# Retuning which feed-forward units also carry a step of the down-projection weight sums

A Trainium2 kernel in Tile, reviewed for correctness before it was run.

## The reference

~~~python
import math
import jax, jax.numpy as jnp
from jax import lax
import numpy as np
D_MODEL = 1024
BATCH = 1
SEQ = 512
DEPTH = 2
N_MIXERS = 2
N_POOL_LAYERS = (DEPTH + 1) // 2
N_ATTN_LAYERS = DEPTH // 2
ALPHA = (2.0 * DEPTH) ** 0.25
BETA = (8.0 * DEPTH) ** -0.25
LN_EPS = 1e-5
POOL_WINDOWS = (2, 4, 8, 16)
N_GROUPS = len(POOL_WINDOWS)
GROUP_W = D_MODEL // N_GROUPS
HEAD_DIM = 64
N_HEADS = D_MODEL // (2 * HEAD_DIM)
V_DIM = 2 * HEAD_DIM
D_ATTN = N_HEADS * V_DIM
Q_BLOCK = 128
NUM_BUCKETS = 32
MAX_EXACT = NUM_BUCKETS // 2
MAX_DISTANCE = 128
D_FF = ((int(math.ceil(8 * D_MODEL / 3)) + 255) // 256) * 256
kernel_name = "hybrid_pool_diffattn_deepnorm"
def _layernorm(x, g, b):
    xf = x.astype(jnp.float32)
    mu = jnp.mean(xf, axis=-1, keepdims=True)
    var = jnp.mean(jnp.square(xf - mu), axis=-1, keepdims=True)
    y = (xf - mu) * lax.rsqrt(var + LN_EPS)
    return (y * g.astype(jnp.float32) + b.astype(jnp.float32)).astype(x.dtype)
def _multiscale_pool(x, w, scale):
    B, S, D = x.shape
    xg = x.astype(jnp.float32).reshape(B, S, N_GROUPS, GROUP_W)
    cs = jnp.pad(jnp.cumsum(xg, axis=1), ((0, 0), (1, 0), (0, 0), (0, 0)))
    t = jnp.arange(S)
    pooled = []
    for g, win in enumerate(POOL_WINDOWS):
        hi = cs[:, 1:, g]
        lo = jnp.pad(cs[:, :S + 1 - win, g], ((0, 0), (win - 1, 0), (0, 0)))
        cnt = jnp.minimum(t + 1, win).astype(jnp.float32)[None, :, None]
        pooled.append((hi - lo) / cnt)
    pooled = jnp.stack(pooled, axis=2)
    mixed = jnp.einsum('bsgc,gcd->bsgd', pooled - xg, w.astype(jnp.float32))
    return (mixed.reshape(B, S, D) * scale.astype(jnp.float32)).astype(x.dtype)
def _rel_bucket(rel):
    n = jnp.maximum(rel, 0)
    is_small = n < MAX_EXACT
    nf = jnp.maximum(n, 1).astype(jnp.float32)
    large = MAX_EXACT + (jnp.log(nf / MAX_EXACT) / math.log(MAX_DISTANCE / MAX_EXACT)
                         * (NUM_BUCKETS - MAX_EXACT)).astype(jnp.int32)
    large = jnp.minimum(large, NUM_BUCKETS - 1)
    return jnp.where(is_small, n, large)
def _diff_attention(x, w_qkv, w_o, lam_p, subln_g, rel_table, lambda_init):
    B, S, D = x.shape
    qkv = x @ w_qkv
    q, k, v = jnp.split(qkv, 3, axis=-1)
    q = q.reshape(B, S, N_HEADS, 2, HEAD_DIM).transpose(0, 2, 3, 1, 4)
    k = k.reshape(B, S, N_HEADS, 2, HEAD_DIM).transpose(0, 2, 3, 1, 4)
    v = v.reshape(B, S, N_HEADS, V_DIM).transpose(0, 2, 1, 3)
    lp = lam_p.astype(jnp.float32)
    lam = (jnp.exp(jnp.sum(lp[0] * lp[1])) - jnp.exp(jnp.sum(lp[2] * lp[3])) + lambda_init)
    sm_scale = HEAD_DIM ** -0.5
    outs = []
    for qb in range(S // Q_BLOCK):
        q0 = qb * Q_BLOCK
        kend = q0 + Q_BLOCK
        s = jnp.einsum('bhcqd,bhckd->bhcqk', q[:, :, :, q0:kend], k[:, :, :, :kend]).astype(jnp.float32) * sm_scale
        rel = (q0 + jnp.arange(Q_BLOCK))[:, None] - jnp.arange(kend)[None, :]
        bias = rel_table[_rel_bucket(rel)].astype(jnp.float32).transpose(2, 0, 1)
        s = jnp.where(rel >= 0, s + bias[None, :, None], -jnp.inf)
        p = jax.nn.softmax(s, axis=-1)
        a = p[:, :, 0] - lam * p[:, :, 1]
        outs.append(jnp.einsum('bhqk,bhkv->bhqv', a.astype(v.dtype), v[:, :, :kend]))
    o = jnp.concatenate(outs, axis=2).astype(jnp.float32)
    o = o * lax.rsqrt(jnp.mean(jnp.square(o), axis=-1, keepdims=True) + LN_EPS)
    o = o * subln_g.astype(jnp.float32) * (1.0 - lambda_init)
    o = o.transpose(0, 2, 1, 3).reshape(B, S, D_ATTN).astype(x.dtype)
    return o @ w_o
def _swiglu(x, w_gate, w_up, w_down):
    return (jax.nn.silu(x @ w_gate) * (x @ w_up)) @ w_down
def setup_inputs(seed: int = 0) -> dict:
    key = jax.random.key(seed)
    ks = jax.random.split(key, 20)
    f32 = jnp.float32
    nrm = lambda k, s: jax.random.normal(k, s, f32)
    x = nrm(ks[0], (BATCH, SEQ, D_MODEL))
    pool_w = nrm(ks[1], (N_POOL_LAYERS, N_GROUPS, GROUP_W, GROUP_W)) * (GROUP_W ** -0.5) * BETA
    pool_scale = 1.0 + 0.02 * nrm(ks[2], (N_POOL_LAYERS, D_MODEL))
    w_qk = nrm(ks[3], (N_ATTN_LAYERS, D_MODEL, 2 * D_ATTN)) * (D_MODEL ** -0.5)
    w_v = nrm(ks[4], (N_ATTN_LAYERS, D_MODEL, D_ATTN)) * (D_MODEL ** -0.5) * BETA
    w_qkv = jnp.concatenate([w_qk, w_v], axis=-1)
    w_o = nrm(ks[5], (N_ATTN_LAYERS, D_ATTN, D_MODEL)) * (D_ATTN ** -0.5) * BETA
    lam_p = 0.1 * nrm(ks[6], (N_ATTN_LAYERS, 4, HEAD_DIM))
    subln_g = 1.0 + 0.02 * nrm(ks[7], (N_ATTN_LAYERS, V_DIM))
    rel_table = 0.5 * nrm(ks[8], (NUM_BUCKETS, N_HEADS))
    w_gate = nrm(ks[9], (DEPTH, D_MODEL, D_FF)) * (D_MODEL ** -0.5) * BETA
    w_up = nrm(ks[10], (DEPTH, D_MODEL, D_FF)) * (D_MODEL ** -0.5) * BETA
    w_down = nrm(ks[11], (DEPTH, D_FF, D_MODEL)) * (D_FF ** -0.5) * BETA
    ln_mix_g = 1.0 + 0.02 * nrm(ks[12], (DEPTH, D_MODEL))
    ln_mix_b = 0.02 * nrm(ks[13], (DEPTH, D_MODEL))
    ln_ffn_g = 1.0 + 0.02 * nrm(ks[14], (DEPTH, D_MODEL))
    ln_ffn_b = 0.02 * nrm(ks[15], (DEPTH, D_MODEL))
    return {"x": x, "pool_w": pool_w, "pool_scale": pool_scale, "w_qkv": w_qkv, "w_o": w_o,
            "lam_p": lam_p, "subln_g": subln_g, "rel_table": rel_table, "w_gate": w_gate,
            "w_up": w_up, "w_down": w_down, "ln_mix_g": ln_mix_g, "ln_mix_b": ln_mix_b,
            "ln_ffn_g": ln_ffn_g, "ln_ffn_b": ln_ffn_b}
def reference(x, pool_w, pool_scale, w_qkv, w_o, lam_p, subln_g, rel_table, w_gate,
              w_up, w_down, ln_mix_g, ln_mix_b, ln_ffn_g, ln_ffn_b):
    for i in range(DEPTH):
        j = i // N_MIXERS
        if i % N_MIXERS == 0:
            h = _multiscale_pool(x, pool_w[j], pool_scale[j])
        else:
            lambda_init = 0.8 - 0.6 * math.exp(-0.3 * i)
            h = _diff_attention(x, w_qkv[j], w_o[j], lam_p[j], subln_g[j], rel_table, lambda_init)
        x = _layernorm(ALPHA * x + h, ln_mix_g[i], ln_mix_b[i])
        x = _layernorm(ALPHA * x + _swiglu(x, w_gate[i], w_up[i], w_down[i]), ln_ffn_g[i], ln_ffn_b[i])
    return x
_drawn_inputs = setup_inputs
def setup_inputs(seed=0):
    import zlib
    import numpy as np
    out = dict(_drawn_inputs(seed))
    spreads = {}
    factors = {'pool_scale': 8.0, 'subln_g': 8.0}
    for name, (base, spread) in spreads.items():
        noise = np.random.default_rng([zlib.crc32(name.encode()), seed]).standard_normal(out[name].shape)
        drawn = base * np.exp(spread * noise) if base else spread * noise
        out[name] = __import__('jax').numpy.asarray(drawn.astype(out[name].dtype))
    for name, factor in factors.items():
        out[name] = (out[name] * factor).astype(out[name].dtype)
    return out
~~~

## The kernel before

This version passed the check below.

Parts that the change does not touch are left out, as marked.

~~~python
import math
from contextlib import ExitStack
import ml_dtypes
import numpy as np
import concourse.bass as bass
import concourse.tile as tile
from concourse import mybir
from concourse._compat import with_exitstack
from concourse.masks import make_identity
F32 = mybir.dt.float32
F32R = mybir.dt.float32r
BF16 = mybir.dt.bfloat16
AF = mybir.ActivationFunctionType
ALU = mybir.AluOpType
P = 128
S = 512
D = 1024
FF = 2816
DEPTH = 2
KB = D // P
SB = S // P
FB = FF // P
HEADS = 8
HD = 64
WINDOWS = (2, 4, 8, 16)
GW = D // 4
ALPHA = (2.0 * DEPTH) ** 0.25
EPS = 1e-5
LAMBDA_INIT = 0.8 - 0.6 * math.exp(-0.3 * 1)
NUM_BUCKETS = 32
MAX_EXACT = 16
MAX_DISTANCE = 128
MASKED = -1.0e30
LINE = 640
NEAR = 512
BAND = 144
OFF = [0, 128, 384, 768]
AOFF = [896, 256, 640, 0]
AW = 1408
NSC = 1280
WBUFS = 6
RAWS = 5
HALF = FB // 2
DOWN = ("P1", "Q5", "P6", "Q3", "P7", "P2", "Q4")
SPLIT = (3, 4, 5, 6, 7, 8, 9, 10)
EARLY = (1, 0)
PRE = SPLIT[:2]
SUMS = 1
NO_SUMS = (3, 3, 10)
SPARED = {2: 6}
ORDER = "f0 f1 f2 f3 p3 f4 p4 f5 p5 p6 p7 p8 p9 p10".split()
def units(layer):
    todo = [(u[0], int(u[1:])) for u in ORDER]
    return [u for u in todo if u[0] == "p" or u[1] >= EARLY[layer]]
def lookahead(k, p):
    return 4 if k in PRE else 6
AFFINE = {("P6", 2): (0, 1), ("P6", 3): (1, 1), ("Q3", 1): (2, 0), ("Q3", 2): (3, 0)}
GATE = ("P1", "Q5", "P6", "Q3", "P7", "P2", "Q4")
BEGUN = ("P6", "Q5", "P7", "Q3", "Q4")
PAIRS = [(0, 2), (2, 2), (4, 2), (6, 2), (8, 2), (10, 1)]
@with_exitstack
def trunk(ctx, tc, x, wall, pscale, lam_p, subln, table, lng, lnb, band, first, onehot, out):
    nc = tc.nc
    keep = ctx.enter_context(tc.tile_pool(name="keep", bufs=1))
    ps = ctx.enter_context(tc.tile_pool(name="ps", bufs=8, space=bass.MemoryType.PSUM))
    dram = ctx.enter_context(tc.tile_pool(name="dram", bufs=1, space=bass.MemoryType.DRAM))
    def bank(name):
        return ps.tile([P, 512], F32, tag="bank", name=name)
    xt = keep.tile([P, 2, 2, KB, 256], F32R, name="xt")
    def region(name):
        return keep.tile([P, 8192], F32R, tag="region", name=name)
    pooled = region("pooled").rearrange("p (i k t) -> p i k t", i=2, k=KB)
    ph, pl = pooled[:, 0], pooled[:, 1]
    def weight_pair(name):
        return tuple(
            keep.tile([P, 1024], F32R, tag=f"w{q}", name=f"{name}{q}", bufs=WBUFS) for q in "hl"
        )
    first_pair = weight_pair("pw0")
    res = keep.tile([P, SB, D], F32, name="res")
    def load_x(s):
        for d in range(2):
            c = slice(d * 512, (d + 1) * 512)
            nc.sync.dma_start(out=res[:, s, c], in_=x[s * P : (s + 1) * P, c])
    parts = {}
    raws = {}
    fetched = [0]
    divided = [0]
    attn = 2 + 3 * FB
    vrow = {c: attn + 2 * c for c in range(4)}
    qrow = attn + 8
    def rows_of_ffn(layer, c):
        g = list(range(c, c + 2 * EARLY[layer]))
        g += [c + 4 * k + i for k in PRE for i in (0, 3)]
        for kind, i in units(layer):
            g += [c + 2 * i + j for j in range(2)] if kind == "f" else [c + 4 * i + j for j in range(4)]
        return g + list(range(c + 2 * FB, c + 3 * FB))
    order_of_rows = (
        [vrow[0], vrow[0] + 1, vrow[3], vrow[3] + 1, qrow, qrow + 1, vrow[0], vrow[0] + 1]
        + [qrow + 2, qrow + 3, vrow[2], vrow[2] + 1]
        + list(range(qrow + 4, qrow + 2 * HEADS))
    )
    rows_of_wall = [0, 1] + rows_of_ffn(0, 2)
    attn = len(rows_of_wall)
    rows_of_wall += order_of_rows + list(range(qrow + 2 * HEADS, qrow + 3 * HEADS))
    rows_of_wall += rows_of_ffn(1, qrow + 3 * HEADS)
    total = len(rows_of_wall)
    added = {attn + 6 + r: vrow[1] + r for r in range(2)}
    by_dma = {attn + c for c in (9, *range(12, 24))}
    def fetch(upto):
        while fetched[0] < min(upto, total):
            c = fetched[0]
            raws[c] = keep.tile([P, 1024], F32, tag="raw", name=f"raw{c}", bufs=RAWS)
            nc.sync.dma_start(out=raws[c], in_=wall[rows_of_wall[c]])
            if c in added:
                nc.gpsimd.dma_start(out=raws[c], in_=wall[added[c]], accum_op=ALU.add)
            fetched[0] += 1
    def split(dst_h, dst_l, src, scale=1.0, low=None):
        if scale != 1.0:
            nc.scalar.mul(dst_h, src, scale)
            nc.vector.scalar_tensor_tensor(
                dst_l, src, scale, dst_h.bitcast(F32), op0=ALU.mult, op1=ALU.subtract
            )
        else:
            nc.scalar.copy(dst_h, src)
            (low or nc.vector).tensor_tensor(dst_l, src, dst_h.bitcast(F32), op=ALU.subtract)
    def ready(upto, low=None):
        while divided[0] < min(upto, total):
            c = divided[0]
            fetch(c + RAWS)
            h, l = weight_pair(f"w{c}")
            raw = raws.pop(c)
            if c in by_dma:
                nc.scalar.copy(h, raw)
                nc.scalar.mul(l, raw, -1.0)
                nc.gpsimd.dma_start(
                    out=l, in_=wall[rows_of_wall[c]].bitcast(F32R), accum_op=ALU.add
                )
            else:
                split(h, l, raw, low=low)
            parts[c] = (h, l)
            divided[0] += 1
    def weights(c):
        ready(c + 1)
        return parts[c]
    def mm3(acc, a, b, start, stop):
        (ah, al), (bh, bl) = a, b
        nc.tensor.matmul(acc, ah, bh, start=start, stop=False)
        nc.tensor.matmul(acc, ah, bl, start=False, stop=False)
        nc.tensor.matmul(acc, al, bh, start=False, stop=stop)
    ident = keep.tile([P, P], F32, name="ident")
    make_identity(nc, ident)
    mhalf = keep.tile([P, 1], F32, name="mhalf")
    nc.gpsimd.memset(mhalf, -0.5)
    eps_t = keep.tile([P, 1], F32, name="eps_t")
    nc.gpsimd.memset(eps_t, EPS)
    gT = keep.tile([P, 2 * DEPTH, KB], F32, name="gT")
    bT = keep.tile([P, 2 * DEPTH, KB], F32, name="bT")
    def x_at(k, lo, hi):
        if hi - lo > 256:
            return tuple(xt[:, :, i, k, :] for i in range(2))
        a = lo // 256
        return tuple(xt[:, a, i, k, lo - 256 * a : hi - 256 * a] for i in range(2))
    def wide(acc, lo, hi):
        return acc.rearrange("p (a b) -> p a b", a=2) if hi - lo > 256 else acc[:, lo:hi]
    gbs = {}
    def load_gb(n):
        gb = keep.tile([P, 2, D], F32, tag="gb", name=f"gb{n}")
        nc.sync.dma_start(out=gb[:, 0, :], in_=lng[n : n + 1, :].broadcast_to([P, D]))
        nc.sync.dma_start(out=gb[:, 1, :], in_=lnb[n : n + 1, :].broadcast_to([P, D]))
        gbs[n] = gb
    def residual(s, d, acc, scale=ALPHA):
        z = res[:, s, d * 512 : (d + 1) * 512]
        nc.vector.scalar_tensor_tensor(z, z, scale, acc, op0=ALU.mult, op1=ALU.add)
    stats = {}
    def stat(n, s, d):
        if (n, s) not in stats:
            stats[n, s] = keep.tile([P, 2, 6], F32, tag="st", name=f"st{n}_{s}", bufs=4)
        nc.vector.bn_stats(stats[n, s][:, d, :], res[:, s, d * 512 : (d + 1) * 512])
    scales = {}
    def spread_of(n, s):
        mv = keep.tile([P, 2], F32, tag="mv", name=f"mv{n}_{s}", bufs=2)
        nc.vector.bn_aggr(mv, stats.pop((n, s)))
        rs = keep.tile([P, 1], F32, tag="rs", name=f"rs{n}_{s}", bufs=2)
        nc.vector.tensor_scalar(rs, mv[:, 1:2], scalar1=EPS, scalar2=None, op0=ALU.add)
        nc.gpsimd.tensor_tensor(rs, rs, mhalf, op=ALU.pow)
        scales[n, s] = (mv, rs)
    def norm(n, s, done=None):
        if (n, s) not in scales:
            spread_of(n, s)
        mv, rs = scales.pop((n, s))
        z = res[:, s, :]
        if not done:
            nc.vector.tensor_scalar(
                z, z, scalar1=mv[:, 0:1], scalar2=rs, op0=ALU.subtract, op1=ALU.mult
            )
            return
        gb = gbs[n]
        halves = [slice(d * 512, (d + 1) * 512) for d in range(2)]
        for c in halves:
            nc.vector.scalar_tensor_tensor(
                z[:, c], z[:, c], mv[:, 0:1], gb[:, 0, c], op0=ALU.subtract, op1=ALU.mult
            )
        for c in halves:
            nc.vector.scalar_tensor_tensor(
                z[:, c], z[:, c], rs, gb[:, 1, c], op0=ALU.mult, op1=ALU.add
            )
            done(s, c)
    def affine(n, s, d=None):
        c = slice(0, D) if d is None else slice(d * 512, (d + 1) * 512)
        z = res[:, s, c]
        gb = gbs[n]
        nc.vector.tensor_tensor(z, z, gb[:, 0, c], op=ALU.mult)
        nc.vector.tensor_tensor(z, z, gb[:, 1, c], op=ALU.add)
    turns = {}
    def transposed(n, s):
        turns[n, s] = [bank(f"pt{n}_{s}_{i}") for i in range(2)]
        for kk in range(KB):
            nc.tensor.transpose(
                turns[n, s][kk // 4][:, kk % 4 * P : (kk % 4 + 1) * P],
                res[:, s, kk * P : (kk + 1) * P],
                ident,
            )
    def turned(n, s, kept=None):
        for i, pt in enumerate(turns.pop((n, s))):
            if kept:
                y = kept[i][:, :, s % 2 * P : (s % 2 + 1) * P]
            else:
                y = keep.tile([P, 4, P], F32, tag="y", name=f"y{n}_{s}_{i}", bufs=2)
            for k in range(4):
                kk = 4 * i + k
                nc.scalar.activation(
                    y[:, k, :],
                    pt[:, k * P : (k + 1) * P],
                    AF.Identity,
                    bias=bT[:, n, kk : kk + 1],
                    scale=gT[:, n, kk : kk + 1],
                )
            o = (s % 2) * P
            split(*(xt[:, s // 2, j, 4 * i : 4 * i + 4, o : o + P] for j in range(2)), y)
    def turned_apart(n, s):
        o = (s % 2) * P
        pts = turns.pop((n, s))
        ys = [
            keep.tile([P, 4, P], F32, tag="y", name=f"y{n}_{s}_{i}", bufs=2) for i in range(2)
        ]
        hs, ls = (
            [xt[:, s // 2, j, 4 * i : 4 * i + 4, o : o + P] for i in range(2)] for j in range(2)
        )
        def affine_of(i, k):
# ... lines 250 to 272 left out
    def tall_step(step):
        if step == 0:
            talls.append(keep.tile([P, 2, D], F32, tag="gb", name="tall"))
# ... lines 276 to 278 left out
    lines = dram.tile([HEADS, LINE], F32, name="lines")
    ctx.enter_context(tc.manual_schedule())
    with tc.tile_pool(name="pool", bufs=1) as pp:
        bnd = pp.tile([P, 4, BAND], BF16, name="bnd")
        nc.scalar.dma_start(out=bnd, in_=band)
        load_x(0)
        d0 = pp.tile([16, 4, 16], F32, name="d0")
        nc.scalar.dma_start(out=d0, in_=first)
        scrow = pp.tile([1, D], F32, name="scrow")
# ... lines 288 to 294 left out
        tb = pp.tile([33, HEADS], F32, name="tb")
        nc.gpsimd.memset(tb, MASKED)
        nc.sync.dma_start(out=tb[:32, :], in_=table)
        oh_ = pp.tile([33, NEAR], F32, name="oh_")
# ... lines 299 to 301 left out
        fh = pp.tile([P, 4, 256], F32R, name="fh")
        bh = pp.tile([P, 4, 512], F32R, name="bh")
        fl = pp.tile([P, 4, 256], F32R, name="fl")
# ... lines 305 to 315 left out
        one = pp.tile([1, P], F32R, name="one")
        nc.gpsimd.memset(one.bitcast(F32), 1.0)
        sch = pp.tile([1, D], F32R, name="sch")
        scl = pp.tile([1, D], F32R, name="scl")
# ... lines 320 to 436 left out
        tbh = pp.tile([33, HEADS], F32R, name="tbh")
        tbl = pp.tile([33, HEADS], F32R, name="tbl")
        ohr = pp.tile([33, NEAR], F32R, name="ohr")
        line = pp.tile([HEADS, LINE], F32, name="line")
        far = pp.tile([HEADS, 1], F32, name="far")
# ... lines 442 to 476 left out
    ROWS = [slice(k, k + n) for k, n in PAIRS]
    def ffn(layer, late):
# ... lines 479 to 485 left out
        with tc.tile_pool(name=f"ffn{layer}", bufs=1) as fp:
            hid = fp.tile([P, FB, S], F32, name=f"hid{layer}")
            xs = region(f"xs{layer}").rearrange("p (m i k t) -> p m i k t", m=4, i=2, k=4)
            order = [k + j * HALF for k in range(HALF) for j in range(2)]
            tsum = dram.tile([4, len(PAIRS), P, 1024], F32, name=f"tsum{layer}")
            ssum = dram.tile([P, 2, 2, HALF, 256], F32, name=f"ssum{layer}")
# ... lines 492 to 499 left out
            def fetch_item(j):
                p, i = items[j]
                w = 512 * PAIRS[i][1]
                t = keep.tile([P, 1024], F32, tag="raw", name=f"r{layer}_{j}", bufs=RAWS)[:, :w]
# ... lines 504 to 618 left out
            def gated(f, pg, pu):
                sg = keep.tile([P, S], F32, tag="y", name=f"sg{layer}_{f}", bufs=2)
# ... lines 621 to 661 left out
            def load_terms(k):
# ... lines 663 to 671 left out
                else:
                    t = keep.tile([P, 2, 2, 512], F32, tag="gb", name=f"b{layer}_{k}")
# ... lines 674 to 696 left out
            def sum_hidden(k):
                first, second = hid[:, k, :256], hid[:, k, 256:]
                a12, a22 = hid[:, k + HALF, :256], hid[:, k + HALF, 256:]
                u = fp.tile([P, 2, 256], F32, tag="u", name=f"u{layer}_{k}", bufs=1)
                v = fp.tile([P, 2, 2, 256], F32R, tag="v", name=f"v{layer}_{k}", bufs=2)
# ... lines 702 to 824 left out
            def plain(f):
# ... lines 826 to 835 left out
                if f < SB:
                    affine(n - 1, f, f // 2)
                if f not in NO_SUMS:
                    weight_sums()
                if f == 3:
# ... lines 841 to 843 left out
            def strassen(k):
# ... lines 845 to 850 left out
                def tile_of(i):
                    return keep.tile([P, S], F32, tag="y", name=f"sg{layer}_{k}_{i}", bufs=2)
                for p in BEGUN if begun else GATE:
# ... lines 854 to 883 left out
                    elif p == "Q4":
                        tt(first, both(g0), first, op=ALU.mult)
                        tt(second, both(g1), second, op=ALU.mult)
                if k not in NO_SUMS[1:]:
                    weight_sums()
                if k not in SPARED:
# ... lines 890 to 988 left out
    def attention():
        n = 2
        with tc.tile_pool(name="attn", bufs=1) as ap:
            lp = ap.tile([P, 4, HD], F32, tag="bias", name="lp", bufs=2)
# ... lines 993 to 996 left out
            gcol = ap.tile([P, 1], F32, name="gcol")
            nc.sync.dma_start(out=gcol, in_=subln.rearrange("o p -> p o"))
            ones = ap.tile([P, P], F32R, name="ones")
            nc.gpsimd.memset(ones.bitcast(F32), 1.0)
            nlam = ap.tile([P, 1], F32, name="nlam")
            vals = ap.tile([P, SB, D], F32, name="vals")
# ... lines 1003 to 1006 left out
            def quarter_tile(tag, name):
                if tag[0] == "p":
                    t = ap.tile([P, NSC], F32, tag=tag, name=name)
                else:
                    t = ap.tile([P, AW], F32R, tag=tag, name=name).bitcast(F32)
                return t[:, :1024].rearrange("p (k t) -> p k t", k=4)
            r0, r1, r2, r3 = (quarter_tile(t, f"r{t}") for t in ("p0", "p1", "ah", "al"))
            def scalars():
                lj = ap.tile([P, HD], F32, name="lj")
                le = ap.tile([P, 2], F32, name="le")
# ... lines 1017 to 1063 left out
            def split_values(h):
                vh = ap.tile([P, SB, P], F32R, tag="vh", name=f"vh{h}")
                vl = ap.tile([P, SB, P], F32R, tag="vl", name=f"vl{h}")
# ... lines 1067 to 1078 left out
            def split_query(h, nm, acc):
                if h == 0:
                    tags = (("sqh", F32R), ("sql", F32R)) if nm == "q" else (("sq", F32), ("rso", F32))
                    hh, ll = (ap.tile([P, S], d, tag=t, name=f"{nm}{t}") for t, d in tags)
# ... lines 1083 to 1088 left out
            def load_bias(h):
                t = ap.tile([P, S], F32, tag="bias", name=f"bias{h}", bufs=2)
# ... lines 1091 to 1100 left out
            def start_scores(h):
                soft[h] = [ap.tile([P, NSC], F32, tag=f"p{c}", name=f"p{c}_{h}") for c in range(2)]
                mn = ap.tile([P, 4, 2], F32, tag="mn", name=f"mn{h}", bufs=2)
                sm = ap.tile([P, 4, 2], F32, tag="sm", name=f"sm{h}", bufs=2)
                w1 = ap.tile([P, 4], F32, tag="w1", name=f"w1_{h}", bufs=2)
# ... lines 1106 to 1167 left out
            def mix(h):
# ... lines 1169 to 1179 left out
                sq = ap.tile([P, S], F32, tag="sq", name=f"sq{h}")
                sh = ap.tile([P, S], F32R, tag="sqh", name=f"sqh{h}")
                sl = ap.tile([P, S], F32R, tag="sql", name=f"sql{h}")
# ... lines 1183 to 1185 left out
            def root(h):
# ... lines 1187 to 1190 left out
                rs = ap.tile([P, S], F32, tag="rso", name=f"rso{h}")
# ... lines 1192 to 1294 left out
            ah, al = (ap.tile([P, AW], F32R, tag=t, name=t) for t in ("ah", "al"))
# ... lines 1296 to 1443 left out
def kernel(**inputs):
# ... lines 1445 to 1468 left out
    args = [
        nc.dram_tensor(n, a.shape, mybir.dt.from_np(a.dtype), kind="ExternalInput").ap()
        for n, a in arrays.items()
    ]
    args.append(nc.dram_tensor("out", (S, D), F32, kind="ExternalOutput").ap())
# ... lines 1474 to 1478 left out
~~~

## The change

The feed-forward block interleaves plain units and Strassen units. Between their matmuls it slips in `weight_sums()` steps, which prepare the combined down-projection weights in the DRAM tile `tsum`. `NO_SUMS` names the units that carry no such step, so that the vector engine and the DMA queue are not overloaded there. The change moves one pause from Strassen unit 3 to unit 4, so the sums resume sooner after the plain units and unit 4 is relieved.

~~~diff
--- before.py
+++ after.py
@@ -45,9 +45,9 @@
 SPLIT = (3, 4, 5, 6, 7, 8, 9, 10)
 EARLY = (1, 0)
 PRE = SPLIT[:2]
 SUMS = 1
-NO_SUMS = (3, 3, 10)
+NO_SUMS = (3, 4, 10)
 SPARED = {2: 6}
 ORDER = "f0 f1 f2 f3 p3 f4 p4 f5 p5 p6 p7 p8 p9 p10".split()
 def units(layer):
     todo = [(u[0], int(u[1:])) for u in ORDER]
~~~

## The check

The check is the build for the chip, then a run in the instruction-level simulator with its race detector on. The run must end, and the outputs must be finite and agree with the reference within bounds. The ways it can end:

A. it passes
B. a data race: two accesses to the same memory (SBUF, PSUM or DRAM) that nothing orders, a PSUM bank conflict among them
C. a semaphore race: a wait that different increments can meet, or an increment or clear that is not ordered with a wait and can change what the wait sees
D. deadlock or hang: instructions wait on each other for ever, whether the build finds the cycle, the simulator stops, or the run times out
E. NaN or inf turns up in an output or on the way
F. wrong values: finite, but they differ from the reference by more than the check allows
G. a read of memory that was never written or still holds another tile's data, or an access out of bounds
H. the build refuses the kernel: no space, an operand or instruction that the hardware rules do not allow, or a check of the builder such as low-precision accumulation
I. the chip stops the program with an error

## The review, before the run

Only one constant changes. No shape, dtype, PSUM bank or engine assignment moves directly. The questions are how often `weight_sums()` runs, and when.

**Count of calls.** `NO_SUMS` is read in two places with different meanings:
- `plain(f)` tests `if f not in NO_SUMS`, against the whole tuple.
- `strassen(k)` tests `if k not in NO_SUMS[1:]`.

`ORDER` holds plain units f0 to f5 and Strassen units p3 to p10, 14 in all.

Before, with (3, 3, 10), f3, p3 and p10 are skipped. The calls fall at f0, f1, f2, f4, p4, f5, p5, p6, p7, p8, p9, which is 11.

After, with (3, 4, 10), the new 4 acts in both tests. Skipped are f3, f4, p4 and p10. The calls fall at f0, f1, f2, p3, f5, p5, p6, p7, p8, p9, which is 10. The pause was not moved: p3 was gained, but both f4 and p4 were lost.

In layer 0, `EARLY` takes f0 out of `units`. Its `affine(n - 1, f, f // 2)` is still needed, so f0's work presumably still runs there. The difference of one call holds in either layer.

**How many calls are needed.** `HALF = FB // 2` is 11. In its `else` branch, `load_terms(k)` makes one tile `[P, 2, 2, 512]` named `b{layer}_{k}`, the size of two weight rows of 1024. That is rows k and k + 11 of the down projection. One call appears to handle one k, so 11 calls are needed. The old skip list supplies exactly 11, the last at p9. An explicit skip of 10 would be pointless if the function returned quietly once finished, which suggests a hand-counted schedule.

**Consequence.** With ten calls, blocks 0 to 9 are summed and block 10 is not. `PAIRS` ends in `(10, 1)`, so block 10 is the whole of pair 5. The slices `tsum[:, 5, :, :512]` would then have no writer. The down phase fetches items by product and pair through `fetch_item`, with `w = 512 * PAIRS[i][1]`. The products that use weight sums would load those unwritten bytes into a `raw` tile, and the splits and matmuls would consume them. Fresh memory is NaN in the simulator, so this cannot pass as a small numerical error. Layer 0 should meet it first.

**What could save it.** A drain loop after the units, or one at the start of the down phase, would make the count irrelevant. The body of `weight_sums` and the down phase are not shown, so this remains open.

**Order and slots.**
- The `gb` tag has one slot, shared by `load_gb`, `tall` and the `b` tiles. The plain `affine` calls finish at f3, and the shown `if f == 3:` block follows them. A sum at p3 comes after that, so it should only wait longer for its load.
- A term tile loaded but never consumed would not hold `gb` for ever, because it can be released after its DMA. A deadlock is unlikely.
- The `raw`, `w` and `y` rings and the PSUM bank order do not visibly change. Tile derives the semaphores from tile accesses, so the earlier sum at p3 should not create a race.
- The arithmetic, the residual and the layer norms are unchanged when all sums exist.
- SBUF sizes do not change, so running out of space is not expected.

The place that deserves the least trust is the whole-tuple test in `plain`. Together with the new 4, it removes the eleventh sum. Whether the failure is reported as an unwritten read or as the NaN it yields is less certain than the missing write.

Chances: A 24%, B 2%, C 1%, D 5%, E 25%, F 3%, G 36%, H 3%, I 1%.

Forecast: G

## The result

The version produced NaN or inf.

~~~text
NonfiniteError: tsum0_539 has 65536 nan elements, 100%
~~~

## Why

The fault is the 4 in `NO_SUMS = (3, 4, 10)`, read through two tests. `plain(f)` tests `if f not in NO_SUMS`, the whole tuple. `strassen(k)` tests `if k not in NO_SUMS[1:]`. The first entry binds only plain units; the later entries bind both kinds.

With (3, 3, 10), the units in `ORDER` that call `weight_sums()` are f0, f1, f2, f4, p4, f5, p5, p6, p7, p8 and p9: eleven calls. With (3, 4, 10), p3 gains a call, but f4 and p4 both lose theirs. That leaves f0, f1, f2, p3, f5, p5, p6, p7, p8 and p9: ten calls. How layer 0 runs its early f0 is in lines left out, but the loss of one call does not depend on it.

`HALF = FB // 2` is 11, and `PAIRS` covers blocks 0 to 10. Eleven calls fit one block per call, and ten leave block 10 without its sum. Block 10 is alone in the last pair, `(10, 1)`. On that reading nothing fills that pair in `tsum`.

The message agrees in size. `fetch_item` takes `w = 512 * PAIRS[i][1]`, which is 512 for the last pair and 1024 for every other. A load of 128 partitions by 512 columns holds 65536 elements, the number reported. A load of any other pair would hold 131072, and a pair with one of its two blocks missing would be half NaN, not 100%. The name `tsum0` places it in layer 0, the first feed-forward block. So the message fits a load of the last pair, made before anything had written it, that found the simulator's NaN fill.

No repair is shown. Going back to `NO_SUMS = (3, 3, 10)` restores the eleventh call; that is the version that passed. To keep the skip at p4 and the call at p3, the smallest edit is in `plain`: test `if f not in NO_SUMS[:1]`. Plain units then skip only f3, Strassen units skip p4 and p10, and the calls are f0, f1, f2, p3, f4, f5, p5, p6, p7, p8 and p9, eleven again. This is not run. By the count, it supplies the missing write rather than hiding it. Filling `tsum` with zeros beforehand would only silence the NaN, since the down projection would still lack block 10's sums.

`SPARED`, `EARLY`, `ORDER` and the buffer counts are the same in both versions.

Some things stay unsettled. The body of `weight_sums` is left out, so one block per call is inferred from the counts and the size in the message. The message does not say whether the access was a read or a write. It also does not tell a sum that is never written from one that a later line would write after the load. Nor is it shown that a call at p3 meets no other trouble there.

## On a chip

Yes, by the code: the down projection of layer 0, and of layer 1 by the same count, would use whatever the DRAM held in place of block 10's sums, so the outputs would be wrong and could well look finite. This rests on the call count and the size in the message; no skill page says what unwritten HBM contains.

## The review in hindsight

The review named the cause and chose the wrong letter. The deciding step was to read `NO_SUMS` at both places and list the calls: "The pause was not moved: p3 was gained, but both f4 and p4 were lost." It then tied the missing call to the lone block of `(10, 1)` and named `tsum[:, 5, :, :512]`, whose width matches the reported 65536 elements.

The wrong step was going from an unwritten read to letter G. The review itself wrote "Fresh memory is NaN in the simulator", and that is the way this read of `tsum` showed up here. `tsum` in layer 0 is, in the lines shown, an F32 tile in the `dram` pool. Following its own sentence through would have put E first; it left E at 25% and G at 36%.

## What to carry to other kernels

When a schedule constant is edited, find every place that reads it and list the calls before and after; a tuple tested whole in one place and sliced in another does not mean the same thing twice. Compare the number of calls with the number of blocks that later code consumes. Divide a reported element count by 128 partitions and match the width to a slice in the code: here 512 pointed to the one single-block pair. A float DRAM tile that was never written shows up in this simulator as NaN when it is loaded, as `tsum0` did here.
